# A change to a kernel

A Trainium2 kernel in raw Bass. Each change is traced through the code before it is run; then its result is given, and at the end why.

## The inputs

From the reference program:

~~~python
D_MODEL = 1024
BATCH = 1
SEQ = 1024
DEPTH = 2
DEC_BATCH = 8
DEC_SEQ = 1
PAST_LEN = 2048
PAGE_SIZE = 128
N_META = 16
QBLK = 128
N_BUCKETS = 32
MAX_DIST = 128
EPS = 1e-6
A_HEADS = 8
A_KV = 2
A_GROUP = A_HEADS // A_KV
A_DH = 64
A_DV = 2 * A_DH
A_WIDTH = A_HEADS * A_DV
B_HEADS = 4
B_DK = 128
B_DV = 128
B_WIDTH = B_HEADS * B_DV
B_QKV = 2 * B_HEADS * B_DK + B_WIDTH
CONV_W = 4
GDN_CHUNK = 64
C_HEADS = 8
C_KV = 2
C_GROUP = C_HEADS // C_KV
C_DH = 128
C_WIDTH = C_HEADS * C_DH
IDX_HEADS = 8
IDX_DIM = 64
TOPK_MAX = 256
N_BIAS_HEADS = A_HEADS
N_EVEN = (DEPTH + 1) // 2
N_ODD = DEPTH // 2
EVEN_COLS = (A_HEADS * 2 * A_DH, A_KV * 2 * A_DH, A_KV * A_DV, A_WIDTH, B_QKV, B_WIDTH, B_HEADS, B_HEADS)
ODD_COLS = (C_HEADS * C_DH, C_KV * C_DH, C_KV * C_DH, C_WIDTH, IDX_HEADS * IDX_DIM, IDX_DIM, IDX_HEADS)
kernel_name = 'hybrid_diffattn_gdn_dsa_step'
~~~

The reference program's inputs, by name, type and shape:

~~~text
x_prompt: float32 [1, 1024, 1024]
x_sample: float32 [8, 1, 1024]
cache_a_k: float32 [1, 160, 128, 2, 2, 64]
cache_a_v: float32 [1, 160, 128, 2, 128]
state_b_s: float32 [1, 8, 4, 128, 128]
state_b_conv: float32 [1, 8, 3, 1536]
cache_c_k: float32 [1, 160, 128, 2, 128]
cache_c_v: float32 [1, 160, 128, 2, 128]
cache_c_idx: float32 [1, 160, 128, 64]
page_table: int32 [8, 16]
meta: float32 [16, 1024]
bias_table: float32 [32, 8]
final_norm: float32 [1024]
norm_e: float32 [1, 1024]
w_in_e: float32 [1, 1024, 4616]
w_out_e: float32 [1, 1536, 1024]
lam_q1: float32 [1, 64]
lam_k1: float32 [1, 64]
lam_q2: float32 [1, 64]
lam_k2: float32 [1, 64]
subln_a: float32 [1, 128]
conv_b: float32 [1, 4, 1536]
a_log_b: float32 [1, 4]
dt_bias_b: float32 [1, 4]
norm_b: float32 [1, 128]
norm_o: float32 [1, 1024]
w_in_o: float32 [1, 1024, 3144]
w_out_o: float32 [1, 1024, 1024]
~~~

## The kernel

This version passes the check below. Parts that the changes do not touch are left out, as marked.

~~~python
from contextlib import ExitStack
import numpy as np
import concourse.bass as bass
import concourse.mybir as mybir
F32 = mybir.dt.float32
I32 = mybir.dt.int32
BF16 = mybir.dt.bfloat16
ALU = mybir.AluOpType
ACT = mybir.ActivationFunctionType
AX = mybir.AxisListType.X
P = 128
D = 1024
KC = D // P
N_META, SEQ, NB = 16, 1024, 8
L = N_META + SEQ
T = L + NB
FULL = L // P
TAIL = L - FULL * P
LAST = T - FULL * P
NT = FULL + 1
EPS = 1e-6
PAGE, N_PAGES = 128, 16
PAST = PAGE * N_PAGES
H, KV, G = 8, 2, 4
LAM_INIT = 0.8 - 0.6
B_H = 4
CONV = 4
TOPK = 256
NEG = -1e30
SAMPLE_ROW = 32
SLICES = [(0, 350), (350, 350), (700, 348)]
FAR = FULL * P + P - 1
BIAS_W = FAR + P
TOK_K, TOK_V, TOK_G, TOK_R = 0, 256, 512, 1536
TOK_W = 1536 + 520
KV_COLS = [(1024, 512, TOK_K, False)]
GATE_COLS = [(1536, 512, TOK_G, True), (2048, 512, TOK_G + 512, True)]
REST_0 = [(4096, 512, TOK_R, True), (4608, 8, TOK_R + 512, False)]
REST_1 = [(3072, 72, TOK_R, False)]
MID = 2560
def row_view(ap):
    return ap.rearrange("(o n) -> o n", o=1)
# ... lines 43 to 47 left out
class Steps:
    def __init__(self, eng, sem, base=0):
        self.eng, self.sem, self.base, self.n = eng, sem, base, 0
    def after(self, ins):
        self.n += 1
        ins.then_inc(self.sem, 1)
        self.eng.wait_ge(self.sem, self.base + self.n)
def alone(eng, m):
    eng.sem_inc(m.s_idle, 1)
def load_rows(nc, m, io, tag, next_load=None):
    rows_in = m.sem(f"{tag}_rows_in")
    with nc.Block() as block:
        @block.sync
        def _(sp):
            xp = io["x_prompt"].rearrange("b s d -> (b s) d")
            xs = io["x_sample"].rearrange("b s d -> (b s) d")
            first = P - N_META
            sp.dma_start(m.h[0:N_META, 0, :], io["meta"]).then_inc(rows_in, 16)
            sp.dma_start(m.h[N_META:P, 0, :], xp[0:first, :]).then_inc(rows_in, 16)
            body = xp[first:first + (FULL - 1) * P, :].rearrange("(t p) d -> p t d", p=P)
            sp.dma_start(m.h[:, 1:FULL, :], body).then_inc(rows_in, 16)
            sp.dma_start(m.h[0:TAIL, FULL, :], xp[SEQ - TAIL:SEQ, :]).then_inc(rows_in, 16)
            sp.dma_start(m.h[TAIL:LAST, FULL, :], xs).then_inc(rows_in, 16)
# ... lines 71 to 92 stand in the diff
        squares = E(nc.sbuf_tensor(f"{tag}_squares", [P, D], F32))
        ss = E(nc.sbuf_tensor(f"{tag}_ss", [P, NT], F32))
        rstd = E(nc.sbuf_tensor(f"{tag}_rstd", [P, NT], F32))
        scaled = E(nc.sbuf_tensor(f"{tag}_scaled", [P, 2, D], F32))
        gain_t = E(nc.sbuf_tensor(f"{tag}_gain", [P, KC], F32))
        gain_in, root, sq_step, scaled_ready, turned, copied, inverse = (
            m.sem(f"{tag}_{x}") for x in ("gain_in", "root", "sq_step", "scaled", "turned", "copied", "inverse"))
        with nc.Block() as block:
            @block.scalar
            def _(act):
                with nc.allow_non_contiguous_dma(reason="a gain vector onto partitions"):
                    act.dma_start(gain_t[:], gain.rearrange("(c p) -> p c", p=P)).then_inc(gain_in, 16)
                own_steps = Steps(act, sq_step)
                for t in range(NT):
                    r = P if t < FULL else LAST
                    own_steps.after(nc.scalar.activation(squares[0:r], m.h[0:r, t, :], ACT.Square,
                                                         accum_out=ss[0:r, t:t + 1]))
                nc.scalar.activation(rstd[:, 0:FULL], ss[:, 0:FULL], ACT.Sqrt, scale=1.0 / D,
                                     bias=m.eps[:, 0:1])
                nc.scalar.activation(rstd[0:LAST, FULL:NT], ss[0:LAST, FULL:NT], ACT.Sqrt, scale=1.0 / D,
                                     bias=m.eps[0:LAST, 0:1]).then_inc(root, 1)
                act.wait_ge(inverse, 1)
                def tile(t, turn, slot, r):
                    act.wait_ge(turned, t + 1)
                    alone(act, m)
                    nc.scalar.activation(scaled[0:r, slot], m.h[0:r, bass.ds(t, 1), :], ACT.Copy,
                                         scale=rstd[0:r, bass.ds(t, 1)]).then_inc(scaled_ready, 1)
                over_tiles(act, tile)
            @block.vector
            def _(dve):
# ... lines 123 to 127 left out
                def tile(t, turn, slot, r):
                    dve.wait_ge(turned, t + 3)
                    src = m.ps[:, 2 * slot:2 * slot + 2, :].rearrange("p a (b c) -> p (a b) c", c=P)[:, :, 0:r]
# ... lines 131 to 135 left out
            def _(pe):
                pe.sem_inc(turned, 2)
                def tile(t, turn, slot, r):
                    pe.wait_ge(scaled_ready, t + 1)
                    pe.wait_ge(copied, t + 1)
                    for c in range(KC):
                        bank, at = 2 * slot + c // 4, (c % 4) * P
                        last = nc.tensor.transpose(m.ps[:, bank, at:at + r], scaled[0:r, slot, c * P:(c + 1) * P],
                                                   m.ident[0:r, 0:r])
                    last.then_inc(turned, 1)
                over_tiles(pe, tile)
# ... lines 147 to 149 left out
        def _(sp):
            for program in sync:
                program(sp)
        @block.tensor
        def _(pe):
            for program in tensor:
                program(pe)
        @block.scalar
        def _(act):
            for program in scalar:
                program(act)
        @block.vector
        def _(dve):
            for program in vector:
                program(dve)
def token_programs(own, nc, m, w, groups, tok, tag, two=True, spare=None):
    starts = [sum(g[1] for g in groups[:j]) for j in range(len(groups))]
    width = sum(g[1] for g in groups)
    by_act = [j for j, g in enumerate(groups) if g[3] or not two]
    by_dve = [j for j in range(len(groups)) if j not in by_act]
    n_act, n_dve = len(by_act), len(by_dve)
# ... lines 171 to 177 left out
    E = own.enter_context
    own_width = width - (groups[-1][1] if spare is not None else 0)
    wt = E(nc.sbuf_tensor(f"{tag}_w", [P, KC, own_width], F32))
    weights = [wt[:, :, a:a + g[1]] if a < own_width else spare for a, g in zip(starts, groups)]
    rows = E(nc.sbuf_tensor(f"{tag}_rows", [P, 2, KC, P], F32))
    stage = E(nc.sbuf_tensor(f"{tag}_stage", [P, 2, width], F32))
    w_in = [m.sem(f"{tag}_w_in{j}") for j in range(len(groups))]
    rows_ready, product, act_out, dve_out = (
        m.sem(f"{tag}_{x}") for x in ("rows", "product", "act_out", "dve_out"))
    stored = [m.sem(f"{tag}_stored{s}") for s in range(2)]
    wr = w.rearrange("(c p) n -> p c n", p=P)
# ... lines 189 to 231 left out
    def vector(dve):
        if n_dve:
            dve.sem_inc(dve_out, n_dve)
            def tile(t, turn, slot, r):
                for j in by_dve:
                    dve.wait_ge(product, len(groups) * t + j + 1)
                    if j == by_dve[0]:
                        dve.wait_ge(stored[slot], per_tile * (turn + 1))
                    nc.vector.tensor_copy(stage[0:r, slot, starts[j]:starts[j] + groups[j][1]],
                                          m.ps[0:r, j, 0:groups[j][1]]).then_inc(dve_out, 1)
            over_tiles(dve, tile)
    def tensor(pe):
        def tile(t, turn, slot, r):
            pe.wait_ge(rows_ready, t + 1)
            for j, g in enumerate(groups):
                pe.wait_ge(w_in[j], 16)
                if j in by_act:
                    pe.wait_ge(act_out, n_act * t + by_act.index(j) + 1)
                else:
                    pe.wait_ge(dve_out, n_dve * t + by_dve.index(j) + 1)
                for c in range(KC):
                    last = nc.tensor.matmul(m.ps[0:r, j, 0:g[1]], rows[:, slot, c, 0:r],
                                            weights[j][:, c, :],
                                            start=(c == 0), stop=(c == KC - 1))
# ... lines 256 to 277 stand in the diff
    def load(sp):
        def turn(n, i, part):
            for s in range(2):
# ... lines 281 to 287 stand in the diff
            for s in range(2):
                pe.wait_ge(w_in[s], 16 * n + 16)
                for j in range(2):
                    for k, (t0, tn) in enumerate(SLICES):
                        pe.wait_ge(first_out if j == 0 else second_out, NS * (2 * n + s) + k + 1)
                        for c in range(KC):
                            last = nc.tensor.matmul(m.ps[:, NS * j + k, 0:tn],
                                                    wring[:, s, c, j * P:(j + 1) * P],
                                                    m.actT[:, c, t0:t0 + tn],
                                                    start=(c == 0), stop=(c == KC - 1))
                        last.then_inc(product, 1)
        over_turns(pe, turn)
    def evacuate(eng, tiles, copy):
        for j in tiles:
            eng.sem_inc(first_out if j == 0 else second_out, NS)
        def turn(n, i, part):
            for s in range(2):
                for j in tiles:
                    for k, (t0, tn) in enumerate(SLICES):
                        eng.wait_ge(product, credit + NS * (2 * (2 * n + s) + j) + k + 1)
                        copy(part[2][:, bass.ds(4 * i + 2 * s + j, 1), t0:t0 + tn],
                             m.ps[:, NS * j + k, 0:tn]).then_inc(first_out if j == 0 else second_out, 1)
        over_turns(eng, turn)
# ... lines 311 to 320 left out
def feature_units(own, nc, m, w, first, dest, tag):
    tiles = dest.shape[1]
    NS = len(SLICES)
    wring = own.enter_context(nc.sbuf_tensor(f"{tag}_w", [P, 2, KC, 2 * P], F32))
    w_in = [m.sem(f"{tag}_w_in{s}") for s in range(2)]
    product, copied = m.sem(f"{tag}_product"), m.sem(f"{tag}_copied")
    wr = w.rearrange("(c p) n -> p c n", p=P)
# ... lines 328 to 343 left out
    def copy(act, u):
        t0, tn = SLICES[u % NS]
        act.wait_ge(product, u + 1)
        nc.scalar.activation(dest[:, u // NS, t0:t0 + tn], m.ps[:, u % (2 * NS), 0:tn], ACT.Copy,
                             scale=64 ** -0.5).then_inc(copied, 1)
    return load, make, copy
def gate_programs(own, nc, m, io):
    NG = NT + NB
    E = own.enter_context
# ... lines 353 to 357 left out
    cleared, raw_in, magnitude, exps, step = (m.sem("dg_" + n) for n in
                                              ("cleared", "raw_in", "magnitude", "exps", "step"))
    def load(sp):
        c0 = TOK_R + 512
# ... lines 362 to 380 left out
        steps = Steps(dve, step)
# ... lines 382 to 386 left out
        steps.after(nc.vector.scalar_tensor_tensor(out=x[:], in0=x[:], scalar=0.0, in1=e[:], op0=ALU.max,
                                                   op1=ALU.add))
        steps.after(nc.vector.scalar_tensor_tensor(out=m.gates[:, :, 0:4], in0=x[:], scalar=-1.0,
                                                   in1=head(rate[:]), op0=ALU.mult, op1=ALU.mult))
# ... lines 391 to 393 left out
def convolve_and_normalise(nc, m, io):
    NF, NQK = 12, 2 * B_H
    NS = len(SLICES)
    with ExitStack() as own:
        E = own.enter_context
# ... lines 399 to 403 left out
        past_in, turned, copied, conv_out, conv_step, sample_out, silued, stored = (
            m.sem("cv_" + x) for x in ("past_in", "turned", "copied", "out", "step", "sample", "silued", "stored"))
        taps = NB * 3
        sq = E(nc.sbuf_tensor("l2_sq", [P, 2, T], F32))
        root = E(nc.sbuf_tensor("l2_root", [P, 2, T], F32))
        epsq = E(nc.sbuf_tensor("l2_epsq", [P, 1], F32))
        squared, summed, rooted, scaled, inverse, eps_set = (
            m.sem("l2_" + x) for x in ("squared", "summed", "rooted", "scaled", "inverse", "eps_set"))
# ... lines 412 to 528 left out
        E = own.enter_context
        sb = lambda name, shape: E(nc.sbuf_tensor("dp_" + name, shape, F32))
# ... lines 531 to 533 left out
        gu, far, decay, low_up = mats("gu", 1), mats("far", 1), mats("decay", 1), mats("low_up", 2)
# ... lines 535 to 554 left out
        ps = lambda g, bank, k0, k1, r, c: m.ps[:, 4 * g + bank, :].rearrange("p (k h c) -> p k h c", k=2, h=HG)[
            0:r, k0:k1, :, 0:c]
        part = lambda t, g, k0, k1, r, c: t[0:r, g, k0:k1, :, 0:c]
# ... lines 558 to 635 left out
                    def copy(g, dst, src, out):
                        nc.scalar.copy(dst, src).then_inc(s[g][out], 1)
# ... lines 638 to 846 left out
def delta_samples(nc, m, io):
    NS_ = NB * B_H
    with ExitStack() as own:
        E = own.enter_context
        sb = lambda name, shape: E(nc.sbuf_tensor("ds_" + name, shape, F32))
# ... lines 852 to 859 left out
        with nc.Block() as block:
            @block.sync
            def _(sp):
                sp.dma_start(S[:], io["state_b_s"][0].rearrange("b h k v -> k (b h) v")).then_inc(s["in_"], 16)
                sp.dma_start(gate[:], m.tok[L:T, TOK_R:TOK_R + 512]).then_inc(s["in_"], 16)
                with nc.allow_non_contiguous_dma(reason="a gain vector onto partitions"):
                    sp.dma_start(norm_g[:], io["norm_b"].rearrange("o p -> p o")).then_inc(s["in_"], 16)
                sp.wait_ge(s["state_out"], NB)
                sp.dma_start(io["sb_s"][0].rearrange("b h k v -> k (b h) v"), S[:]).then_inc(s["stored"], 16)
                sp.wait_ge(s["stored"], 16)
            @block.scalar
            def _(act):
                nc.scalar.activation(eg[:], m.gates[:, NT:NT + NB, 0:4], ACT.Exp).then_inc(s["eg_out"], 1)
                act.wait_ge(s["o_mm"], 1)
                nc.scalar.copy(o[:], m.ps[:, 3, 0:NS_].rearrange("p (b h) -> p b h", h=B_H))
                nc.scalar.activation(osq[:], m.ps[:, 3, 0:NS_], ACT.Square).then_inc(s["osq_out"], 1)
                act.wait_ge(s["sum_mm"], 1)
                nc.scalar.activation(rs[:], m.ps[:, 4, 0:NS_], ACT.Sqrt, scale=1.0 / P, bias=m.eps[:, 0:1])\
                    .then_inc(s["rs_out"], 1)
# ... lines 879 to 902 left out
            def _(dve):
# ... lines 904 to 910 left out
                n0 = steps.n
                wide = lambda ap: ap.rearrange("p b h -> p h b").to_broadcast([P, B_H, P])
                eye = m.ident[:].rearrange("p (o c) -> p o c", o=1).to_broadcast([P, B_H, P])
                with dve.Fori(0, NB) as b:
# ... lines 915 to 920 left out
                    k = m.mixT[:, B_H:2 * B_H, bass.ds(L + b, 1)].to_broadcast([P, B_H, P])
                    steps.after(nc.vector.tensor_tensor(ku[:], m.ps[:, 1, :].rearrange("p (h c) -> p h c", h=B_H), k,
                                                        ALU.mult))
                    nc.vector.tensor_tensor(sample, sample, ku[:], ALU.add).then_inc(s["state_out"], 1)
                steps = Steps(dve, s["own_step"], 2 * NB + n0)
                dve.wait_ge(s["osq_out"], 1)
                steps.after(nc.vector.tensor_scalar(o[:], o[:], norm_g[:, 0:1], None, ALU.mult))
                dve.wait_ge(s["gate_mm"], 1)
                steps.after(nc.vector.tensor_tensor(o[:], o[:], m.ps[:, 5, 0:NS_].rearrange("p (h b) -> p b h", b=NB),
                                                    ALU.mult))
                dve.wait_ge(s["rs_out"], 1)
# ... lines 932 to 987 stand in the diff
        k = E(nc.sbuf_tensor(f"{tag}_k", [P, NT, KV * P], F32))
        kv_in, turned, cleared = (m.sem(f"{tag}_{x}") for x in ("in", "turned", "cleared"))
        with nc.Block() as block:
            @block.sync
            def _(sp):
                sp.wait_ge(cleared, 1)
                for dst, c0 in ((k, TOK_K), (m.v, TOK_V)):
                    src = tok[:, c0:c0 + KV * P]
                    sp.dma_start(dst[:, 0:FULL, :], src[0:FULL * P].rearrange("(t p) c -> p t c", p=P))\
                        .then_inc(kv_in, 16)
                    sp.dma_start(dst[0:LAST, FULL, :], src[FULL * P:T]).then_inc(kv_in, 16)
                sp.wait_ge(kv_in, 64)
            @block.tensor
            def _(pe):
                pe.wait_ge(kv_in, 64)
                for g in range(KV):
                    for t in range(NT):
                        r = P if t < FULL else LAST
                        last = nc.tensor.transpose(m.ps[:, 3 * g + t // 4, t % 4 * P:t % 4 * P + r],
                                                   k[0:r, t, g * P:(g + 1) * P], m.ident[0:r, 0:r])
                last.then_inc(turned, 1)
            @block.vector
            def _(dve):
                dve.memset(m.v[:, FULL, :], 0.0).then_inc(cleared, 1)
                dve.wait_ge(turned, 1)
                for g in range(KV):
                    for j in range(3):
                        n = min(512, T - 512 * j)
                        nc.vector.tensor_copy(m.kT[:, g, 512 * j:512 * j + n], m.ps[:, 3 * g + j, 0:n])
# ... lines 1017 to 1022 left out
        self.groups = [(a, min(4, self.nb - a)) for a in range(0, self.nb, 4)]
def pipeline(first, last, stages):
    for k in range(first, last + max(lag for _, lag in stages)):
        for stage, lag in stages:
            if first <= k - lag < last:
                stage(k - lag)
def prompt_attention(nc, m, tok, diff, out_gain):
# ... lines 1030 to 1032 left out
    NEAR = 2 * P
    with ExitStack() as own:
        E = own.enter_context
        sb = lambda name, shape: E(nc.sbuf_tensor(f"{tag}_{name}", shape, F32))
        bias = sb("bias", [P, H, NEAR])
# ... lines 1038 to 1046 left out
        gain = sb("gain", [P, 1])
# ... lines 1048 to 1059 left out
        for n, (p, _) in enumerate(heads):
# ... lines 1061 to 1295 left out
                    steps = Steps(dve, s["step"], 2 * p.t)
# ... lines 1297 to 1317 left out
        E = own.enter_context
        sb = lambda name, shape: E(nc.sbuf_tensor(f"{tag}_{name}", shape, F32))
        bias, gate = sb("bias", [R, KV, NEAR]), sb("gate", [R, KV, P])
# ... lines 1321 to 1324 left out
        gain, sel = sb("gain", [P, 1]), sb("sel", [TAIL, R])
# ... lines 1326 to 1332 left out
            def _(sp):
                sp.dma_start(sel[:], m.sel_tail).then_inc(s["sel_in"], 16)
                for r in range(TAIL):
                    rows = slice(r * G, r * G + G)
                    at = FAR - P - r
                    sp.dma_start(bias[rows], m.bias[:, at:at + NEAR].rearrange("(k j) e -> j k e", j=G))\
                        .then_inc(s["bias_in"], 16)
                if diff:
                    with nc.allow_non_contiguous_dma(reason="a gain vector onto partitions"):
                        sp.dma_start(gain[:], out_gain.rearrange("o p -> p o")).then_inc(s["gain_in"], 16)
            @block.gpsimd
            def _(pool):
                for n in range(KV):
                    for c in range(NC):
                        kind = c if diff else 2
                        last = nc.gpsimd.tensor_tensor(by_head(q[:, n, c, :]), m.qT[:, G * n:G * n + G, q0:q0 + TAIL],
                                                       m.halves_wide[:, kind:kind + 1, 0:TAIL]
                                                       .to_broadcast([P, G, TAIL]), ALU.mult)
                    last.then_inc(s["q_ready"], 1)
# ... lines 1352 to 1451 left out
                steps = Steps(dve, s["step"])
# ... lines 1453 to 1466 left out
    COLS = 32
# ... lines 1468 to 1475 left out
        E = own.enter_context
        sb = lambda name, shape: E(nc.sbuf_tensor(f"{tag}_{name}", shape, F32))
        qz = sb("qz", [P, NB * KV, COLS])
        pages = sb("pages", [P, RING, N_PAGES, KV * P])
# ... lines 1480 to 1485 left out
        part = sb("part", [P, 2, KV * P])
        mx, den, parity = sb("mx", [R, 2]), sb("den", [R, 2]), sb("parity", [R, 2])
        o, osq, rs = sb("o", [P, NO]), sb("osq", [P, NO]), sb("rs", [P, NO])
        gain = sb("gain", [P, 1])
# ... lines 1490 to 1534 left out
            def _(pool):
                for u in range(UNITS):
                    load_unit(pool, u, POOL_PAGES, pool_in)
# ... lines 1538 to 1647 left out
                steps = Steps(dve, s["step"])
# ... lines 1649 to 1661 left out
                nc.vector.tensor_scalar(prob[:], prob[:], den[:, 0:1], None, ALU.mult).then_inc(s["scaled"], 1)
# ... lines 1663 to 1694 left out
        E = own.enter_context
        wt = E(nc.sbuf_tensor(f"{tag}_w", [P, chunks, D], F32))
        rows = E(nc.sbuf_tensor(f"{tag}_rows", [P, 2, chunks, P], F32))
        rows_ready, product, added = (m.sem(f"{tag}_{x}") for x in ("rows", "product", "added"))
        w_in = [[m.sem(f"{tag}_w_in{j}{k}") for k in range(2)] for j in range(2)]
        half = chunks // 2
        with nc.Block() as block:
            @block.sync
            def _(sp):
                for j in range(2):
                    for k in range(2):
                        quarter = slice(half * k, half * k + half), slice(512 * j, 512 * j + 512)
                        sp.dma_start(wt[:, quarter[0], quarter[1]],
                                     w.rearrange("(c p) n -> p c n", p=P)[:, quarter[0], quarter[1]])\
                            .then_inc(w_in[j][k], 16)
            @block.scalar
            def _(act):
                act.sem_inc(product, 4)
                def tile(t, turn, slot, r):
                    act.wait_ge(product, 2 * t + 2)
                    nc.scalar.copy(rows[:, slot, :, 0:r], m.actT[:, 0:chunks, bass.ds(t * P, r)])\
                        .then_inc(rows_ready, 1)
                over_tiles(act, tile)
# ... lines 1718 to 1732 left out
            def _(dve):
                dve.sem_inc(added, 2)
                def tile(t, turn, slot, r):
                    dve.wait_ge(product, 2 * t + 6)
                    h = m.h[0:r, bass.ds(t, 1), :].rearrange("p o (a b) -> p (o a) b", b=512)
                    nc.vector.tensor_tensor(h, h, m.ps[0:r, 2 * slot:2 * slot + 2, :], ALU.add).then_inc(added, 1)
                over_tiles(dve, tile)
# ... lines 1740 to 1743 left out
        def _(sp):
            full = m.h_dram[0:FULL * P, :].rearrange("(t p) d -> p t d", p=P)
            pairs = [(full, m.h[:, 0:FULL, :]), (m.h_dram[FULL * P:T, :], m.h[0:LAST, FULL, :])]
            for dram, sbuf in pairs:
                sp.dma_start(*((dram, sbuf) if save else (sbuf, dram))).then_inc(moved, 16)
            sp.wait_ge(moved, 32)
# ... lines 1750 to 1752 left out
        def _(sp):
            for out, r0, r1, c0, c1 in outs:
                sp.dma_start(out, tok[r0:r1, c0:c1]).then_inc(m.s_out, 16)
                m.n_out += 1
def index_scores(nc, m, io):
    HI, PAIRS, COLS, RB = 8, NB // 2, 32, 16
    SP_PAGES = 9
    with ExitStack() as own:
        E = own.enter_context
        sb = lambda name, shape: E(nc.sbuf_tensor("ix_" + name, shape, F32))
        k2, w, causal = sb("k2", [P, NT, P]), sb("w", [P, NT, 8]), sb("causal", [P, P])
        r = sb("relu", [P, 4, L])
        pages = sb("pages", [P, PAIRS, N_PAGES, PAGE])
# ... lines 1766 to 1814 left out
            def _(pool):
                for p in range(PAIRS):
                    for q in range(2):
                        for j in range(SP_PAGES, N_PAGES):
                            load_page(pool, p, q, j, s["pages_pool"])
# ... lines 1820 to 1919 left out
                    nc.vector.tensor_tensor(d, d, causal[0:R, 0:R], ALU.add).then_inc(s["step"], 1)
                dve.wait_ge(s["step"], len(tiles))
# ... lines 1922 to 1937 left out
def choose(nc, m, io):
# ... lines 1939 to 1941 left out
    with ExitStack() as own:
        E = own.enter_context
        sb = lambda name, shape, dt=F32: E(nc.sbuf_tensor("ch_" + name, shape, dt))
# ... lines 1945 to 1952 left out
        bits_in, step, loop_step, found, restored, marked, written = (
            m.sem("ch_" + x) for x in ("bits_in", "step", "loop", "found", "restored", "marked", "written"))
# ... lines 1955 to 2013 left out
        f_load, f_pe, f_act, _, f_out = feature_programs(own, nc, m, w, [(0, H, m.qT)], "pf1", False, float(P) ** -0.5)
        spare = m.actT[:, KC:12, :].rearrange("p a b -> p (a b)")[:, 0:KC * 512].rearrange("p (c n) -> p c n", c=KC)
        t_load, t_store, t_pe, t_act, _ = token_programs(own, nc, m, w, GATE_COLS + KV_COLS, m.tok1, "ptg", False,
                                                         spare)
# ... lines 2018 to 2020 left out
        E = own.enter_context
        gain = E(nc.sbuf_tensor("fn_gain", [P, D], F32))
        squares = E(nc.sbuf_tensor("fn_sq", [P, D], F32))
        y = E(nc.sbuf_tensor("fn_y", [P, NT, D], F32))
        ss, rstd = E(nc.sbuf_tensor("fn_ss", [P, NT], F32)), E(nc.sbuf_tensor("fn_rstd", [P, NT], F32))
# ... lines 2026 to 2041 left out
            def _(dve):
                dve.wait_ge(gain_in, 16)
                dve.wait_ge(root, 1)
                steps = Steps(dve, step)
                for t in range(NT):
                    r = rows(t)
                    steps.after(nc.vector.reciprocal(rstd[0:r, t:t + 1], rstd[0:r, t:t + 1]))
                    nc.vector.scalar_tensor_tensor(out=y[0:r, t], in0=m.h[0:r, t], scalar=rstd[0:r, t:t + 1],
                                                   in1=gain[0:r], op0=ALU.mult, op1=ALU.mult).then_inc(y_out, 1)
# ... lines 2051 to 2115 left out
def build(nc, io):
    with ExitStack() as ctx:
# ... lines 2118 to 2122 left out
        def sem(name):
            in_use.append(nc.alloc_semaphore(name=name))
            return in_use[-1]
        def recycle():
            nc.clear_and_free_semaphores(in_use)
            in_use.clear()
            nc.all_engine_barrier()
        m.sem = sem
        dram = lambda name, shape: nc.dram_tensor(name, shape, F32, kind="Internal").ap()
        m.tok, m.tok1 = dram("tok_rows", (T, TOK_W)), dram("tok_rows_1", (T, TOK_W))
        m.h_dram = dram("h_rows", (T, D))
        m.bias = dram("bias_rows", (H, BIAS_W))
        m.sel_tail = io["c_sel_tail"]
        m.causal, m.bits, m.next_bits, m.flip = io["c_causal"], io["c_bits"], io["c_next_bits"], io["c_flip"]
        m.ps = E(nc.psum_tensor("banks", [P, 8, 512], F32))
        m.ident = E(nc.sbuf_tensor("ident", [P, P], F32))
        m.ones = E(nc.sbuf_tensor("ones", [P, P], F32))
        m.eps = E(nc.sbuf_tensor("eps", [P, 1], F32))
        m.halves = E(nc.sbuf_tensor("halves", [P, 3], F32))
        m.halves_wide = E(nc.sbuf_tensor("halves_wide", [P, 3, P], F32))
# ... lines 2143 to 2157 stand in the diff
                                          io["sa_v"].rearrange("a b l k d -> (a b l) (k d)")))
        with ExitStack() as layer:
            m.qT = layer.enter_context(nc.sbuf_tensor("a_qT", [P, H, T], F32))
# ... lines 2161 to 2167 stand in the diff
            recycle()
            m.kT = layer.enter_context(nc.sbuf_tensor("a_kT", [P, KV, T], F32))
            m.v = layer.enter_context(nc.sbuf_tensor("a_v", [P, NT, KV * P], F32))
            load_kv(nc, m, m.tok, "kv0")
            prompt_attention(nc, m, m.tok, True, io["subln_a"])
            last_tile_attention(nc, m, m.tok, True, io["subln_a"])
            sample_attention(nc, m, io, m.tok, True, io["cache_a_k"],
                             io["cache_a_v"][0].rearrange("n t a b -> n t (a b)"), io["subln_a"])
        recycle()
        with ExitStack() as scope:
            load, store, pe, act, dve = token_programs(scope, nc, m, io["w_in_o"][0], REST_1, m.tok1, "pt1")
# ... lines 2179 to 2184 left out
        with ExitStack() as layer:
            E1 = layer.enter_context
            m.qT = E1(nc.sbuf_tensor("c_qT", [P, H, T], F32))
# ... lines 2188 to 2241 left out
~~~

## The check

Each version is built for the chip and then run in the instruction-level simulator with its race detector on. The run must end, and the outputs must be finite and agree with the reference within bounds. A version can fail by a data race, a semaphore race, a deadlock, NaN or inf, wrong values, a read of memory that it has not written, or a refusal by the build. The simulator fills memory that was never written with NaN and refuses most reads of bytes that still belong to an earlier tile.

## Change 1, to the kernel above

~~~diff
--- before.py
+++ after.py
@@ -71,22 +71,228 @@
             if next_load:
                 next_load(sp)
             sp.wait_ge(rows_in, 16 * 5)
-def load_constants(nc, m, io):
-    consts_in = m.sem("consts_in")
-    with nc.Block() as block:
-        @block.sync
-        def _(sp):
-            sp.dma_start(m.ident[:], io["c_ident"]).then_inc(consts_in, 16)
-            sp.dma_start(m.pages[:], row_view(io["page_table"].rearrange("a b -> (a b)"))).then_inc(consts_in, 16)
-            sp.dma_start(m.halves[:], io["c_halves"]).then_inc(consts_in, 16)
-            sp.wait_ge(consts_in, 48)
-        @block.vector
-        def _(dve):
-            dve.memset(m.ones[:], 1.0)
-            dve.memset(m.eps[:], EPS)
-            dve.wait_ge(consts_in, 48)
-            nc.vector.tensor_copy(m.halves_wide[:], m.halves[:].rearrange("p (c o) -> p c o", o=1)
+def tile_rows(t):
+    return P if t < FULL else LAST
+def front(nc, m, io, w, tok, next_load):
+    groups = KV_COLS + GATE_COLS + REST_0
+    NG = len(groups)
+    starts = [sum(g[1] for g in groups[:j]) for j in range(NG)]
+    width = sum(g[1] for g in groups)
+    by_act = [j for j, g in enumerate(groups) if g[3]]
+    by_dve = [j for j, g in enumerate(groups) if not g[3]]
+    n_act, n_dve = len(by_act), len(by_dve)
+    COLS = 32
+    TURN_BANK, BIAS_BANK = 6, 5
+    with ExitStack() as own:
+        E = own.enter_context
+        sb = lambda name, shape: E(nc.sbuf_tensor("fr_" + name, shape, F32))
+        h, wt, stage = sb("h", [P, NT, D]), sb("w", [P, KC, width]), sb("stage", [P, 2, width])
+        scaled, ss, rstd, gain = sb("scaled", [P, 2, D]), sb("ss", [P, NT]), sb("rstd", [P, NT]), sb("gain", [P, KC])
+        buckets, table, farthest = sb("buckets", [33, BIAS_W]), sb("table", [33, H]), sb("far", [32, H])
+        bias, vec, dots = sb("bias", [H, BIAS_W]), sb("vec", [P, 4, 64]), sb("dots", [P, 2])
+        names = ("ident_in halves_in pages_in gain_in bias_in consts squared root inverse scaled turned copied product "
+                 "act_out dve_out table_out bias_mm bias_out dots_step dots_out lam_exp lam_step bias_stored stored_last")
+        s = {x: m.sem("fr_" + x) for x in names.split()}
+        rows_in = [m.sem(f"fr_rows_in{t}") for t in range(NT)]
+        w_in = [m.sem(f"fr_w_in{j}") for j in range(NG)]
+        stored = [m.sem(f"fr_stored{k}") for k in range(2)]
+        weights = [wt[:, :, a:a + g[1]] for a, g in zip(starts, groups)]
+        parts = [(a, min(512, BIAS_W - a)) for a in range(0, BIAS_W, 512)]
+        xp, xs = io["x_prompt"].rearrange("b s d -> (b s) d"), io["x_sample"].rearrange("b s d -> (b s) d")
+        first = P - N_META
+        spot = lambda t, j: COLS * (j % 4) if t == FULL else 0
+        place = lambda t, j: slice(spot(t, j), spot(t, j) + tile_rows(t))
+        with nc.Block() as block:
+            @block.sync
+            def _(sp):
+                wr = w.rearrange("(c p) n -> p c n", p=P)
+                sp.dma_start(m.ident[:], io["c_ident"]).then_inc(s["ident_in"], 16)
+                for j, g in enumerate(groups):
+                    for k in range(2):
+                        half = slice(KC // 2 * k, KC // 2 * k + KC // 2)
+                        sp.dma_start(weights[j][:, half, :], wr[:, half, g[0]:g[0] + g[1]]).then_inc(w_in[j], 16)
+                next_load(sp)
+                for t in range(FULL):
+                    if t == 3:
+                        sp.wait_ge(s["bias_out"], len(parts))
+                        sp.dma_start(m.bias, bias[:]).then_inc(s["bias_stored"], 16)
+                    sp.wait_ge(s["act_out"], n_act * (t + 1))
+                    sp.wait_ge(s["dve_out"], n_dve * (t + 1))
+                    sp.dma_start(tok[t * P:t * P + P, 0:width], stage[:, t % 2, :]).then_inc(stored[t % 2], 16)
+                sp.wait_ge(s["act_out"], n_act * NT)
+                sp.wait_ge(s["dve_out"], n_dve * NT)
+                for j, g in enumerate(groups):
+                    sp.dma_start(tok[FULL * P:T, g[2]:g[2] + g[1]],
+                                 stage[place(FULL, j), FULL % 2, starts[j]:starts[j] + g[1]])\
+                        .then_inc(s["stored_last"], 16)
+                for k in range(2):
+                    sp.wait_ge(stored[k], 16 * (FULL // 2))
+                sp.wait_ge(s["stored_last"], 16 * NG)
+                sp.wait_ge(s["bias_stored"], 16)
+            @block.gpsimd
+            def _(pool):
+                with nc.allow_non_contiguous_dma(reason="a gain vector onto partitions"):
+                    pool.dma_start(gain[:], io["norm_e"][0].rearrange("(c p) -> p c", p=P)).then_inc(s["gain_in"], 16)
+                pool.dma_start(m.halves[:], io["c_halves"]).then_inc(s["halves_in"], 16)
+                pool.dma_start(m.pages[:], row_view(io["page_table"].rearrange("a b -> (a b)")))\
+                    .then_inc(s["pages_in"], 16)
+                pool.dma_start(buckets[:], io["c_buckets"]).then_inc(s["bias_in"], 16)
+                pool.dma_start(table[0:32], io["bias_table"]).then_inc(s["bias_in"], 16)
+                pool.dma_start(farthest[:], io["bias_table"][31:32, :].to_broadcast([32, H])).then_inc(s["bias_in"], 16)
+                for j, v in enumerate((io["lam_q1"], io["lam_k1"], io["lam_q2"], io["lam_k2"])):
+                    pool.dma_start(vec[:, j], v.to_broadcast([P, 64])).then_inc(s["bias_in"], 16)
+                pool.wait_ge(s["pages_in"], 16)
+            @block.tensor
+            def _(pe):
+                def turn(t):
+                    r = tile_rows(t)
+                    pe.wait_ge(s["scaled"], t + 1)
+                    if t:
+                        pe.wait_ge(s["copied"], t)
+                    for c in range(KC):
+                        last = nc.tensor.transpose(m.ps[:, TURN_BANK + c // 4, (c % 4) * P:(c % 4) * P + r],
+                                                   scaled[0:r, t % 2, c * P:(c + 1) * P], m.ident[0:r, 0:r])
+                    last.then_inc(s["turned"], 1)
+                def free(t, j):
+                    if t:
+                        out, mine = (s["act_out"], by_act) if j in by_act else (s["dve_out"], by_dve)
+                        pe.wait_ge(out, len(mine) * (t - 1) + mine.index(j) + 1)
+                def project(t):
+                    pe.wait_ge(s["copied"], t + 1)
+                    for j, g in enumerate(groups):
+                        free(t, j)
+                        for c in range(KC):
+                            if t == 0 and c % (KC // 2) == 0:
+                                pe.wait_ge(w_in[j], 16 if c == 0 else 32)
+                            last = nc.tensor.matmul(m.ps[:, j, 0:g[1]], m.actT[:, c, t * P:t * P + P],
+                                                    weights[j][:, c, :], start=(c == 0), stop=(c == KC - 1))
+                        last.then_inc(s["product"], 1)
+                def project_last():
+                    pe.wait_ge(s["copied"], NT)
+                    for js in (range(4), range(4, NG)):
+                        for j in js:
+                            free(FULL, j)
+                        for c in range(KC):
+                            for j in js:
+                                last = nc.tensor.matmul(m.ps[place(FULL, j), j, 0:groups[j][1]],
+                                                        m.actT[:, c, FULL * P:T], weights[j][:, c, :],
+                                                        start=(c == 0), stop=(c == KC - 1))
+                                if c == KC - 1:
+                                    last.then_inc(s["product"], 1)
+                pe.wait_ge(s["ident_in"], 16)
+                turn(0)
+                turn(1)
+                for t in range(FULL):
+                    project(t)
+                    if t + 2 < NT:
+                        turn(t + 2)
+                    if t == 1:
+                        pe.wait_ge(s["table_out"], 1)
+                        for k, (a, n) in enumerate(parts):
+                            if k:
+                                pe.wait_ge(s["bias_out"], k)
+                            nc.tensor.matmul(m.ps[0:H, BIAS_BANK, 0:n], table[:], buckets[:, a:a + n], start=True,
+                                             stop=True).then_inc(s["bias_mm"], 1)
+                project_last()
+            @block.scalar
+            def _(act):
+                act.dma_start(h[0:N_META, 0, :], io["meta"]).then_inc(rows_in[0], 16)
+                act.dma_start(h[N_META:P, 0, :], xp[0:first, :]).then_inc(rows_in[0], 16)
+                for t in range(1, FULL):
+                    act.dma_start(h[:, t, :], xp[t * P - N_META:t * P - N_META + P, :]).then_inc(rows_in[t], 16)
+                act.dma_start(h[0:TAIL, FULL, :], xp[SEQ - TAIL:SEQ, :]).then_inc(rows_in[FULL], 16)
+                act.dma_start(h[TAIL:LAST, FULL, :], xs).then_inc(rows_in[FULL], 16)
+                def stats(t):
+                    r = tile_rows(t)
+                    act.wait_ge(rows_in[t], 32 if t in (0, FULL) else 16)
+                    if t >= 2:
+                        act.wait_ge(s["turned"], t - 1)
+                    nc.scalar.activation(scaled[0:r, t % 2], h[0:r, t, :], ACT.Square, accum_out=ss[0:r, t:t + 1])\
+                        .then_inc(s["squared"], 1)
+                    act.wait_ge(s["squared"], t + 1)
+                    nc.scalar.activation(rstd[0:r, t:t + 1], ss[0:r, t:t + 1], ACT.Sqrt, scale=1.0 / D,
+                                         bias=m.eps[0:r, 0:1]).then_inc(s["root"], 1)
+                def scale(t):
+                    r = tile_rows(t)
+                    act.wait_ge(s["inverse"], t + 1)
+                    nc.scalar.activation(scaled[0:r, t % 2], h[0:r, t, :], ACT.Copy, scale=rstd[0:r, t:t + 1])\
+                        .then_inc(s["scaled"], 1)
+                def evacuate(t):
+                    for j in by_act:
+                        act.wait_ge(s["product"], NG * t + j + 1)
+                        if j == by_act[0] and t >= 2:
+                            act.wait_ge(stored[t % 2], 16 * (t // 2))
+                        nc.scalar.activation(stage[place(t, j), t % 2, starts[j]:starts[j] + groups[j][1]],
+                                             m.ps[place(t, j), j, 0:groups[j][1]], ACT.Silu).then_inc(s["act_out"], 1)
+                act.wait_ge(s["consts"], 1)
+                for t in range(2):
+                    stats(t)
+                    scale(t)
+                for t in range(NT):
+                    if t + 2 < NT:
+                        stats(t + 2)
+                        scale(t + 2)
+                    if t == 1:
+                        act.wait_ge(s["dots_out"], 1)
+                        nc.scalar.activation(dots[:], dots[:], ACT.Exp).then_inc(s["lam_exp"], 1)
+                    evacuate(t)
+            @block.vector
+            def _(dve):
+                V = nc.vector
+                dve.memset(m.ones[:], 1.0)
+                dve.memset(m.eps[:], EPS).then_inc(s["consts"], 1)
+                dve.memset(table[32:33], NEG)
+                def inverse(t):
+                    r = tile_rows(t)
+                    dve.wait_ge(s["root"], t + 1)
+                    V.reciprocal(rstd[0:r, t:t + 1], rstd[0:r, t:t + 1]).then_inc(s["inverse"], 1)
+                def copy(t):
+                    r = tile_rows(t)
+                    dve.wait_ge(s["turned"], t + 1)
+                    src = m.ps[:, TURN_BANK:TURN_BANK + 2, :].rearrange("p a (b c) -> p (a b) c", c=P)[:, :, 0:r]
+                    g = gain[:].rearrange("p (c o) -> p c o", o=1).to_broadcast([P, KC, r])
+                    V.tensor_tensor(m.actT[:, 0:KC, t * P:t * P + r], src, g, ALU.mult).then_inc(s["copied"], 1)
+                def evacuate(t):
+                    for j in by_dve:
+                        dve.wait_ge(s["product"], NG * t + j + 1)
+                        if j == by_dve[0] and t >= 2:
+                            dve.wait_ge(stored[t % 2], 16 * (t // 2))
+                        V.tensor_copy(stage[place(t, j), t % 2, starts[j]:starts[j] + groups[j][1]],
+                                      m.ps[place(t, j), j, 0:groups[j][1]]).then_inc(s["dve_out"], 1)
+                def bias_table():
+                    dve.wait_ge(s["bias_in"], 112)
+                    V.tensor_tensor(table[0:32], table[0:32], farthest[:], ALU.subtract).then_inc(s["table_out"], 1)
+                    steps = Steps(dve, s["dots_step"])
+                    for j in range(2):
+                        steps.after(V.tensor_tensor(vec[:, 2 * j], vec[:, 2 * j], vec[:, 2 * j + 1], ALU.mult))
+                        last = V.tensor_reduce(dots[:, j:j + 1], vec[:, 2 * j], AX, ALU.add)
+                    last.then_inc(s["dots_out"], 1)
+                    dve.wait_ge(s["halves_in"], 16)
+                    V.tensor_copy(m.halves_wide[:], m.halves[:].rearrange("p (c o) -> p c o", o=1)
                                   .to_broadcast([P, 3, P]))
+                def bias_out():
+                    for k, (a, n) in enumerate(parts):
+                        dve.wait_ge(s["bias_mm"], k + 1)
+                        V.tensor_copy(bias[:, a:a + n], m.ps[0:H, BIAS_BANK, 0:n]).then_inc(s["bias_out"], 1)
+                    dve.wait_ge(s["lam_exp"], 1)
+                    V.tensor_tensor(m.lam[:], dots[:, 1:2], dots[:, 0:1], ALU.subtract).then_inc(s["lam_step"], 1)
+                    dve.wait_ge(s["lam_step"], 1)
+                    V.tensor_scalar(m.lam[:], m.lam[:], -LAM_INIT, None, ALU.add)
+                inverse(0)
+                dve.wait_ge(s["gain_in"], 16)
+                copy(0)
+                inverse(1)
+                copy(1)
+                for t in range(NT):
+                    if t + 2 < NT:
+                        inverse(t + 2)
+                    if t == 0:
+                        bias_table()
+                    evacuate(t)
+                    if t + 2 < NT:
+                        copy(t + 2)
+                    if t == 1:
+                        bias_out()
 def norm_and_turn(nc, m, gain, tag):
     with ExitStack() as own:
         E = own.enter_context
@@ -256,22 +462,24 @@
                 last.then_inc(product, 1)
         over_tiles(pe, tile)
     return load, store, tensor, scalar, vector
-def project_features(nc, m, w, parts, tag):
+def project_features(nc, m, w, parts, tag, ready=None):
     with ExitStack() as own:
-        load, pe, act, dve, _ = feature_programs(own, nc, m, w, parts, tag, True)
+        load, pe, act, dve, _ = feature_programs(own, nc, m, w, parts, tag, True, ready=ready)
         run(nc, [load], [pe], [act], [dve])
-def feature_programs(own, nc, m, w, parts, tag, two, scale=1.0):
+def load_pair(eng, w, c0, dst, landed):
+    eng.dma_start(dst, w.rearrange("(c p) n -> p c n", p=P)[:, :, c0:c0 + 2 * P]).then_inc(landed, 16)
+def feature_programs(own, nc, m, w, parts, tag, two, scale=1.0, ready=None):
     E = own.enter_context
-    wring = E(nc.sbuf_tensor(f"{tag}_w", [P, 2, KC, 2 * P], F32))
-    w_in = [m.sem(f"{tag}_w_in{s}") for s in range(2)]
+    wring = m.ring if ready else E(nc.sbuf_tensor(f"{tag}_w", [P, 2, KC, 2 * P], F32))
+    w_in = ready or [m.sem(f"{tag}_w_in{s}") for s in range(2)]
     product, first_out, second_out = (m.sem(f"{tag}_{x}") for x in ("product", "first_out", "second_out"))
     credit = 4 * len(SLICES)
     wr = w.rearrange("(c p) n -> p c n", p=P)
     NS = len(SLICES)
-    def over_turns(eng, body):
+    def over_turns(eng, body, skip=0):
         base = 0
         for part in parts:
-            with eng.Fori(0, part[1] // 4) as i:
+            with eng.Fori(0 if base else skip, part[1] // 4) as i:
                 body(base + i, i, part)
             base += part[1] // 4
         return base
@@ -281,7 +489,7 @@
                 sp.wait_ge(product, 2 * NS * (2 * n + s + 1))
                 sp.dma_start(wring[:, s], wr[:, :, bass.ds(part[0] + i * 4 * P + s * 2 * P, 2 * P)])\
                     .then_inc(w_in[s], 16)
-        over_turns(sp, turn)
+        over_turns(sp, turn, 1 if ready else 0)
     def tensor(pe):
         pe.sem_inc(product, credit)
         def turn(n, i, part):
@@ -932,56 +1140,6 @@
                 steps.after(nc.vector.reciprocal(rs[:], rs[:]))
                 out = m.actT[:, H:H + B_H, L:T].rearrange("p h b -> p b h")
                 nc.vector.tensor_tensor(out, o[:], rs[:].rearrange("p (b h) -> p b h", h=B_H), ALU.mult)
-def bias_rows(nc, m, io):
-    with ExitStack() as own:
-        E = own.enter_context
-        buckets = E(nc.sbuf_tensor("br_buckets", [33, BIAS_W], F32))
-        table = E(nc.sbuf_tensor("br_table", [33, H], F32))
-        farthest = E(nc.sbuf_tensor("br_far", [32, H], F32))
-        rows = E(nc.sbuf_tensor("br_rows", [H, BIAS_W], F32))
-        vec = E(nc.sbuf_tensor("br_vec", [P, 4, 64], F32))
-        dots = E(nc.sbuf_tensor("br_dots", [P, 2], F32))
-        names = "in_ table_out mm rows_out stored dots_out lam_exp step"
-        s = {x: m.sem("br_" + x) for x in names.split()}
-        parts = [(a, min(512, BIAS_W - a)) for a in range(0, BIAS_W, 512)]
-        with nc.Block() as block:
-            @block.sync
-            def _(sp):
-                sp.dma_start(buckets[:], io["c_buckets"]).then_inc(s["in_"], 16)
-                sp.dma_start(table[0:32], io["bias_table"]).then_inc(s["in_"], 16)
-                sp.dma_start(farthest[:], io["bias_table"][31:32, :].to_broadcast([32, H])).then_inc(s["in_"], 16)
-                for j, v in enumerate((io["lam_q1"], io["lam_k1"], io["lam_q2"], io["lam_k2"])):
-                    sp.dma_start(vec[:, j], v.to_broadcast([P, 64])).then_inc(s["in_"], 16)
-                sp.wait_ge(s["rows_out"], 1)
-                sp.dma_start(m.bias, rows[:]).then_inc(s["stored"], 16)
-                sp.wait_ge(s["stored"], 16)
-            @block.vector
-            def _(dve):
-                steps = Steps(dve, s["step"])
-                dve.memset(table[32:33], NEG)
-                dve.wait_ge(s["in_"], 112)
-                nc.vector.tensor_tensor(table[0:32], table[0:32], farthest[:], ALU.subtract).then_inc(s["table_out"], 1)
-                for j in range(2):
-                    steps.after(nc.vector.tensor_tensor(vec[:, 2 * j], vec[:, 2 * j], vec[:, 2 * j + 1], ALU.mult))
-                    last = nc.vector.tensor_reduce(dots[:, j:j + 1], vec[:, 2 * j], AX, ALU.add)
-                last.then_inc(s["dots_out"], 1)
-                dve.wait_ge(s["mm"], 1)
-                for j, (a, n) in enumerate(parts):
-                    last = nc.vector.tensor_copy(rows[:, a:a + n], m.ps[0:H, j, 0:n])
-                last.then_inc(s["rows_out"], 1)
-                dve.wait_ge(s["lam_exp"], 1)
-                steps.after(nc.vector.tensor_tensor(m.lam[:], dots[:, 1:2], dots[:, 0:1], ALU.subtract))
-                nc.vector.tensor_scalar(m.lam[:], m.lam[:], -LAM_INIT, None, ALU.add)
-            @block.scalar
-            def _(act):
-                act.wait_ge(s["dots_out"], 1)
-                nc.scalar.activation(dots[:], dots[:], ACT.Exp).then_inc(s["lam_exp"], 1)
-            @block.tensor
-            def _(pe):
-                pe.wait_ge(s["table_out"], 1)
-                for j, (a, n) in enumerate(parts):
-                    last = nc.tensor.matmul(m.ps[0:H, j, 0:n], table[:], buckets[:, a:a + n], start=True, stop=True)
-                last.then_inc(s["mm"], 1)
 def load_kv(nc, m, tok, tag):
     with ExitStack() as own:
         E = own.enter_context
@@ -2143,15 +2301,14 @@
         m.pages = E(nc.sbuf_tensor("pages", [1, NB * N_PAGES], I32))
         m.lam = E(nc.sbuf_tensor("lam", [P, 1], F32))
         m.actT = E(nc.sbuf_tensor("actT", [P, 12, T], F32))
-        load_constants(nc, m, io)
-        bias_rows(nc, m, io)
-        with ExitStack() as scope:
-            load, store, pe, act, dve = token_programs(scope, nc, m, io["w_in_e"][0], KV_COLS + GATE_COLS + REST_0,
-                                                       m.tok, "pt0")
-            m.h = scope.enter_context(nc.sbuf_tensor("h_in", [P, NT, D], F32))
-            load_rows(nc, m, io, "ld0", load)
-            norm_and_turn(nc, m, io["norm_e"][0], "n0")
-            run(nc, [store], [pe], [act], [dve])
+        m.ring = m.actT[:, KC:12, :].rearrange("p a b -> p (a b)")[:, 0:4 * KC * P]\
+            .rearrange("p (s c n) -> p s c n", s=2, c=KC)
+        pf0_in = [E(nc.semaphore(f"pf0_w_in{k}")) for k in range(2)]
+        def load_mix_weights(sp):
+            for k in range(2):
+                load_pair(sp, io["w_in_e"][0], MID + 2 * P * k, m.ring[:, k], pf0_in[k])
+        front(nc, m, io, io["w_in_e"][0], m.tok, load_mix_weights)
+        recycle()
         store_kv(nc, m, m.tok, kv_outputs(io["pa_k"].rearrange("a b l k c d -> (a b l) (k c d)"),
                                           io["pa_v"].rearrange("a b l k d -> (a b l) (k d)"),
                                           io["sa_k"].rearrange("a b l k c d -> (a b l) (k c d)"),
@@ -2161,7 +2318,7 @@
             with ExitStack() as delta:
                 m.mixT = delta.enter_context(nc.sbuf_tensor("b_qkvT", [P, 12, T], F32))
                 m.gates = delta.enter_context(nc.sbuf_tensor("b_gates", [P, NT + NB, 8], F32))
-                project_features(nc, m, io["w_in_e"][0], [(MID, 12, m.mixT)], "pf0")
+                project_features(nc, m, io["w_in_e"][0], [(MID, 12, m.mixT)], "pf0", pf0_in)
                 convolve_and_normalise(nc, m, io)
                 delta_prompt(nc, m, io)
                 delta_samples(nc, m, io)
~~~

### Trace

1. The diff, in order.
- `load_constants` goes; `front` arrives. It uses SBUF `fr_*`, PSUM banks 0-4 (products), 5 (bias) and 6-7 (turns), and about forty semaphores.
- `project_features`/`feature_programs` gain `ready`, `m.ring`, and a `skip` in `over_turns`.
- `bias_rows` goes; its work moves into `front`.
- `build` makes `m.ring` over `m.actT[:, KC:12]`, two held semaphores `pf0_in`, and a `recycle()` after `front`.
- The `pf0` call passes `pf0_in`.

2. Sizes. T=1048, FULL=8, LAST=24, NT=9, BIAS_W=1279, so `parts` has 3 entries. `groups` has NG=5 with width 2056; `by_act`=[1,2,3], `by_dve`=[0,4]. `fr_*` per partition: h 36864, w 65792, stage 16448, scaled 8192, buckets and bias 5116 each, the rest about 1.2 KB, total 138728. Persistent tensors add about 53396 (actT 50304). The sum is near 192 KB against about 208 KiB, so it fits.

3. Is the turn ring safe? `turn(t)` waits `scaled` t+1 and `copied` t, so banks 6-7 were read for t-1. `stats(t)` overwrites `scaled[:, t%2]` after `turned` t-1, which is turn(t-2) complete. For t=2 that is turned>=1. For t=8 it is turned>=7, i.e. turn(6). The root and the in-place reciprocal go root t+1, inverse t+1, then scale. Closed.

4. Can the engines deadlock? Start: ACT stats(0); DVE inverse(0); ACT scale(0); PE turn(0); DVE copy(0), inverse(1); ACT scale(1); PE turn(1) with copied>=1; DVE copy(1).
Trip 0: PE project(0) gives product 5. ACT stats(2) needs turned 1, and scale(2) needs inverse 3, which DVE issues before `bias_table`. PE turn(2) has copied 2. DVE evacuates tile 0, then copy(2).
Trip 1: PE project(1) and turn(3) (scaled 4, inverse 4 from DVE), then the bias matmuls wait `table_out` and `bias_out` k. DVE reaches `bias_out()` after copy(3), and `lam_exp` comes from ACT before its evacuate(1). SP at t=3 wants bias_out>=3, produced in trip 1. No cycle appears.

5. Product banks. `free(t, j)` for t=1, j=3 waits act_out>=3, the evacuation of tile 0's group 3; for t=8, j=0 it waits dve_out>=15. Each is the previous tile's evacuation of that bank. In `project_last` the outputs start at partitions 0, 32, 64, 96 and 0 with 24 rows, each in its own bank j, so no group's `start` clears another's bits (the Trainium skill's PSUM page makes the zero region one bank by the written quadrants). ACT and DVE read the same partitions through `place`. Closed.

6. Stage slots. Evacuate(2) waits stored[0]>=16, evacuate(8) waits stored[0]>=64: tiles 0,2,4,6. Tile 2's store is issued only after act_out>=9, whose evacuation waited for the earlier store, so the waits on `stored` are never shared by two stores in flight. The tail store takes g[2] columns 0, 512, 1024, 1536, 2048, inside TOK_W.

7. The other DMA semaphores of `front`. `bias_in` has 7 DMAs and one wait for 112, the full count. `rows_in[0]` and `rows_in[8]` have two DMAs and wait for 32; others one DMA and 16. `gain_in`, `halves_in`, `pages_in`, `ident_in` have one each. All are full counts.

8. `w_in[j]`. SP issues, with no wait between,
`for k in range(2): ... sp.dma_start(weights[j][:, half, :], ...).then_inc(w_in[j], 16)`
so two DMAs in flight add 16 each to one semaphore. PE does
`if t == 0 and c % (KC // 2) == 0: pe.wait_ge(w_in[j], 16 if c == 0 else 32)`.
At c=0 the value needed is 16 of a possible 32. Does 16 mean the k=0 half has landed? Only if DMA 0's increments all come before any of DMA 1's. The Trainium skill's DMA page states the reverse: each of up to 16 engines posts its own +1 as its share lands, nothing orders DMAs across engines, and two DMAs in flight on one semaphore can meet the first wait before the first has fully landed. For j=0, 12 increments of half 0 plus 4 of half 1 satisfy it, while four engines' share of chunks 0-3 is missing.

9. Does anything else order it? PE reaches project(0) through `ident_in`, `scaled` and `copied`. `ident_in` belongs to an earlier DMA and says nothing of the weights; the others come from ACT and DVE, which never wait on `w_in`. The matmul for c=0 reads `weights[0][:, 0, :]`, bytes of half 0, guarded by this wait alone. The c=4 wait for 32 is a full count, but comes after c=0..3 have read. The same holds for all five groups. The wait can be met by different increments: a semaphore race. The printed output projection gives each quarter its own `w_in[j][k]`, which this code does not.

10. Ring and handover. `m.ring` covers 4096 of 4192 elements of actT rows 8-11; `front` writes only rows 0-7. `load_pair` posts 16 to each separate `pf0_in[k]`, outside `in_use`, so `recycle` leaves them alone. The SP loop starts at i=1: n=1, s=0 waits product>=18, which is credit 12 plus the six products of n=0, s=0. PE at n=0 waits 16, at n=1 32, with the second load issued only after the first was consumed. Mix columns 2560 and 2816 match n=0, s=0 and 1. Closed.

11. Moved values. `consts` orders eps before Sqrt; `halves_wide` follows `halves_in`; table row 32 is memset by DVE before the `table_out` instruction of the same in-order engine; `lam` uses `lam_step`. `m.pages` is awaited by Pool. New DMAs on ACT and Pool are plain copies. All have writers.

12. Weighing. The one fault found is the wait for 16 on `w_in[j]` with both halves in flight; it stands on every schedule as an ambiguous wait, and its stale read is a consequence on some. Deadlock, space and PSUM checks close. The remaining doubt is whether the detector treats same-queue DMA completions as ordered. The forecast is a semaphore race at the first projection.

Verdict before the run: it fails with a semaphore race (chance of passing: 17 in 100).

### Result

The version failed with a semaphore race.

~~~text
SemaphoreRace: PE (I-139) waits for semaphore $137 fr_w_in0 >= 16, which can be met by SP (I-53) (incremented it to 16) and also by SP (I-54) (incremented it to 32): on hardware the wait may pass after either.
~~~

## Trying a fix

Steps 8 and 9 found this. SP I-53 and I-54 are the two half loads for j=0 on `fr_w_in0`, and PE I-139 is its wait for 16. Each half of each of the five groups needs its own semaphore, so that 16 is a full count and the matmuls on chunks 0-3 need not wait for both halves.

~~~diff
--- before.py
+++ after.py
@@ -95,5 +95,5 @@
         s = {x: m.sem("fr_" + x) for x in names.split()}
         rows_in = [m.sem(f"fr_rows_in{t}") for t in range(NT)]
-        w_in = [m.sem(f"fr_w_in{j}") for j in range(NG)]
+        w_in = [[m.sem(f"fr_w_in{j}{k}") for k in range(2)] for j in range(NG)]
         stored = [m.sem(f"fr_stored{k}") for k in range(2)]
         weights = [wt[:, :, a:a + g[1]] for a, g in zip(starts, groups)]
@@ -111,5 +111,5 @@
                     for k in range(2):
                         half = slice(KC // 2 * k, KC // 2 * k + KC // 2)
-                        sp.dma_start(weights[j][:, half, :], wr[:, half, g[0]:g[0] + g[1]]).then_inc(w_in[j], 16)
+                        sp.dma_start(weights[j][:, half, :], wr[:, half, g[0]:g[0] + g[1]]).then_inc(w_in[j][k], 16)
                 next_load(sp)
                 for t in range(FULL):
@@ -164,5 +164,5 @@
                         for c in range(KC):
                             if t == 0 and c % (KC // 2) == 0:
-                                pe.wait_ge(w_in[j], 16 if c == 0 else 32)
+                                pe.wait_ge(w_in[j][c // (KC // 2)], 16)
                             last = nc.tensor.matmul(m.ps[:, j, 0:g[1]], m.actT[:, c, t * P:t * P + P],
                                                     weights[j][:, c, :], start=(c == 0), stop=(c == KC - 1))
~~~

Each of the ten semaphores now gets 16 from one DMA, and PE waits for 16 before chunk 0 and before chunk 4, so no other increment can meet either wait. The change costs five more semaphores, about 45 in `front`, which `recycle` returns; SBUF is unchanged. The other printed counts in `front` are full or ordered by their consumers. What remains is a later fault that this one hid, perhaps where the ring is handed over to `pf0`. Chance of passing: 86 in 100.

The patched version passed the check.

The run confirms that one semaphore per half removes the race; the patched version was not run on a chip. The patch cures the fault: each 16 is now the full count of one load. It adds no order beyond that and keeps the split, so chunks 0 to 3 still need only the first half. The cost is five more semaphores. The ring handover, which the forecast held in doubt, raised no message. The printed code shows no other place to mend.

## Why change 1 failed

The rule is in the message and in the Trainium skill's DMA page: a load's 16 is the sum of separate engines' increments, and two DMAs in flight on one semaphore can fill the count before the first has landed. A chip could be harmed: the first matmuls can read weights that have not landed (not run). Before the change, `token_programs` waited for 16 on `w_in[j]` before all chunks of a group, in each tile; its load lines are left out.

The trace in hindsight. The forecast made before the first run was right. Steps 8 and 9 decided it: two loads on one `w_in[j]`, a first wait for 16 of a possible 32, and no other path from the weights to PE. The result settles the doubt left in step 12 for this wait: the detector does not take the increments of one semaphore by these two DMAs from the same queue as ordered. The patched version leaves the ring handover, the stage slots and the bank reuse as they were, which agrees with steps 3 to 6 and 10 in the simulator only.

To carry over. When a load is split into pieces so that compute can start on the first, check the wait for the first piece. Either only that piece increments its semaphore, or every increment that the wait does not count is ordered after the wait or after the increments that it counts. Otherwise DMAs in flight together can fill the count jointly.
